# A change to a kernel

A Trainium2 kernel in raw Bass. Each change is traced through the code before it is run; then its result is given, and at the end why.

## The inputs

From the reference program:

~~~python
D_MODEL = 1024
BATCH = 1
SEQ = 256
DEPTH = 2
DEC_BATCH = 8
DEC_SEQ = 4
PAST_LEN = 1024
PAGE_SIZE = 128
HEAD_DIM = 64
N_HEADS = D_MODEL // HEAD_DIM
H_SB = N_HEADS // 2
H_MOBA = N_HEADS - H_SB
MOBA_BLOCK = 256
MOBA_TOPK = 3
NSA_HQ = N_HEADS
NSA_HKV = 4
NSA_GROUP = NSA_HQ // NSA_HKV
CMP_BLOCK = 32
CMP_STRIDE = 16
CMP_HIDDEN = 256
SLC_BLOCK = 64
SLC_TOPK = 16
WINDOW = 512
D_FF = ((8 * D_MODEL + 3 * 256 - 1) // (3 * 256)) * 256
ROPE_THETA = 10000.0
NORM_EPS = 1e-6
SB_QBLOCK = 128
GATHER_QBLOCK = 16
N_EVEN = (DEPTH + 1) // 2
N_ODD = DEPTH // 2
EVEN_IN = 3 * N_HEADS * HEAD_DIM
ODD_IN = NSA_HQ * HEAD_DIM + 6 * NSA_HKV * HEAD_DIM + 3 * NSA_HQ
NEG_BIG = -1e30
FORCE_SCORE = 1e9
kernel_name = 'hybrid_stickbreak_moba_nsa_step'
_drawn_inputs = setup_inputs
def setup_inputs(seed: int = 0) -> dict:
    key = jax.random.key(seed)
    ks = jax.random.split(key, 24)
    n_pages = PAST_LEN // PAGE_SIZE
    n_pool = (5 * DEC_BATCH * n_pages + 3) // 4
    win_eff = min(WINDOW, PAST_LEN)
    f32 = jnp.float32
    def nrm(k, shape, scale=1.0):
        return jax.random.normal(k, shape, f32) * scale
    def gain(k, shape):
        return 1.0 + 0.02 * jax.random.normal(k, shape, f32)
    page_table = jax.random.permutation(ks[0], n_pool)[:DEC_BATCH * n_pages].reshape(DEC_BATCH, n_pages).astype(jnp.int32)
    return {
        'x_prompt': nrm(ks[1], (BATCH, SEQ, D_MODEL)),
        'x_sample': nrm(ks[2], (DEC_BATCH, DEC_SEQ, D_MODEL)),
        'cache_kv0': nrm(ks[3], (N_EVEN, n_pool, PAGE_SIZE, 2, N_HEADS, HEAD_DIM)),
        'cache_kv1': nrm(ks[4], (N_ODD, n_pool, PAGE_SIZE, 4, NSA_HKV, HEAD_DIM)),
        'state_win': nrm(ks[5], (N_ODD, DEC_BATCH, win_eff, 2, NSA_HKV, HEAD_DIM)),
        'page_table': page_table,
        'g_mix0': gain(ks[6], (N_EVEN, D_MODEL)),
        'w_in0': nrm(ks[7], (N_EVEN, D_MODEL, EVEN_IN), D_MODEL ** -0.5),
        'g_q0': gain(ks[8], (N_EVEN, HEAD_DIM)),
        'g_k0': gain(ks[9], (N_EVEN, HEAD_DIM)),
        'w_out0': nrm(ks[10], (N_EVEN, N_HEADS * HEAD_DIM, D_MODEL), (N_HEADS * HEAD_DIM) ** -0.5),
        'g_mix1': gain(ks[11], (N_ODD, D_MODEL)),
        'w_in1': nrm(ks[12], (N_ODD, D_MODEL, ODD_IN), D_MODEL ** -0.5),
        'g_q1': gain(ks[13], (N_ODD, HEAD_DIM)),
        'g_k1': gain(ks[14], (N_ODD, 3, HEAD_DIM)),
        'cmp_pe': nrm(ks[15], (N_ODD, 2, CMP_BLOCK, HEAD_DIM), 0.1),
        'cmp_w1': nrm(ks[16], (N_ODD, 2, CMP_BLOCK * HEAD_DIM, CMP_HIDDEN), (CMP_BLOCK * HEAD_DIM) ** -0.5),
        'cmp_w2': nrm(ks[17], (N_ODD, 2, CMP_HIDDEN, HEAD_DIM), CMP_HIDDEN ** -0.5),
        'w_out1': nrm(ks[18], (N_ODD, NSA_HQ * HEAD_DIM, D_MODEL), (NSA_HQ * HEAD_DIM) ** -0.5),
        'g_ffn': gain(ks[19], (DEPTH, D_MODEL)),
        'w_gu': nrm(ks[20], (DEPTH, D_MODEL, 2 * D_FF), D_MODEL ** -0.5),
        'w_down': nrm(ks[21], (DEPTH, D_FF, D_MODEL), D_FF ** -0.5),
    }
def setup_inputs(seed=0):
    import zlib
    import numpy as np
    out = dict(_drawn_inputs(seed))
    spreads = {}
    factors = {'g_mix0': 2.722,
     'g_q0': 8.0,
     'g_k0': 5.224,
     'g_mix1': 2.819,
     'g_q1': 8.0,
     'g_k1': 4.141,
     'g_ffn': 2.985,
     'cmp_pe': 4.449}
    for name, (base, spread) in spreads.items():
        noise = np.random.default_rng([zlib.crc32(name.encode()), seed]).standard_normal(out[name].shape)
        drawn = base * np.exp(spread * noise) if base else spread * noise
        out[name] = __import__('jax').numpy.asarray(drawn.astype(out[name].dtype))
    for name, factor in factors.items():
        out[name] = (out[name] * factor).astype(out[name].dtype)
    return out
~~~

## The kernel

This version passes the check below. Parts that the changes do not touch are left out, as marked.

~~~python
from contextlib import ExitStack
import concourse.bass as bass
from concourse import mybir
import numpy as np
F32 = mybir.dt.float32
I32 = mybir.dt.int32
ALU = mybir.AluOpType
ACT = mybir.ActivationFunctionType
AX = mybir.AxisListType.X
P = 128
D = 1024
KD = D // P
TP, NB, NQ = 256, 8, 4
# ... lines 14 to 17 left out
HD, NH, NKV = 64, 16, 4
# ... lines 19 to 26 left out
NCS = PAST // 16 - 1
NCP = TP // 16 - 1
CH = 256
# ... lines 30 to 38 left out
NG, XB, XW = NCS // 3, 5, 170
# ... lines 40 to 47 left out
def constants():
# ... lines 49 to 64 left out
    co, si = np.cos(ang).astype(np.float32), np.sin(ang).astype(np.float32)
# ... lines 66 to 90 left out
def trunk(nc, off, x_prompt, x_sample, cache_kv0, cache_kv1, state_win, page_table, w_in0, w_out0, w_in1, w_out1,
# ... lines 92 to 94 left out
    with ctx:
        def sb(name, cols, dt=F32, rows=P):
            return ctx.enter_context(nc.sbuf_tensor(name, [rows, cols], dt))
        def sem(name):
            return ctx.enter_context(nc.semaphore(name))
        hT = sb("hT", KD * T)[:].rearrange("p (k t) -> p k t", t=T)
        xT = sb("xT", KD * T)[:].rearrange("p (k t) -> p k t", t=T)
        oT = xT
        y_early = xT.rearrange("p k t -> p (k t)")[:, 0:2 * 512].rearrange("p (t n) -> p t n", t=2)
        ring_t = sb("ring", SLOTS * SLOTW)
        ring = ring_t[:].rearrange("p (s n) -> p s n", s=SLOTS)
        narrow = ring_t[:].rearrange("p (s n) -> p s n", n=NARROW)
        proj_t = sb("proj", 3 * N0)
        proj = proj_t[:].rearrange("p (t n) -> p t n", t=3)
# ... lines 109 to 114 stand in the diff
        big = sb("big", 2 * 8 * 512)
        KT = big[:].rearrange("p (b i n) -> p b i n", b=2, i=8)
        actT = big[:, 0:FT * T].rearrange("p (f t) -> p f t", t=T)
        XS = [big[:, i * 8 * XW:(i + 1) * 8 * XW].rearrange("p (o n) -> p o n", o=8) for i in range(XB)]
# ... lines 119 to 124 left out
        R = sb("rows", 4 * RW)[:].rearrange("p (r n) -> p r n", r=4)
        pq = sb("pq", 2944)
# ... lines 127 to 130 left out
        KR = [x.rearrange("p (h o n) -> p h o n", h=NKV, o=8)
# ... lines 132 to 137 left out
        tsum = [big[:, FT * T:FT * T + HK * HT], qT.rearrange("p k t -> p (k t)")[:, 0:HK * HT], pq[:, 0:HK * HT],
                proj_t[:, 3 * N0 - HK * HT:3 * N0]]
        tsum = [x.rearrange("p (k n) -> p k n", k=HK) for x in tsum]
        hidp = pq[:, 2304:2304 + 4 * 64].rearrange("p (j n) -> p j n", j=4)
# ... lines 142 to 148 stand in the diff
        gc = sb("gc", 4 * KD)
        gr = sb("gr", 6 * HD)
        pec = sb("pec", 32)
        cb = sb("cb", 4)
        rt = sb("rt", 3)
        rst = R[:, 3, 0:T]
        smp_t = sb("smp", 2 * P)
        smp = smp_t[:].rearrange("p (b n) -> p b n", b=2)
        pages = sb("pages", NB * NPG, I32, 1)
        ss = sb("ss", 3 * 28)[:].rearrange("p (t n) -> p t n", t=3)
        gates = sb("gates", 3 * 48)[:].rearrange("p (t n) -> p t n", t=3)
        gp = sb("gp", NH * 6)[:].rearrange("p (h n) -> p h n", h=NH)
        gs = sb("gs", 12)[:].rearrange("p (g n) -> p g n", g=4)
        st = sb("st", 96)
        osm = sb("osm", 2 * HD)[:].rearrange("p (b n) -> p b n", b=2)
        ps = [ctx.enter_context(nc.psum_tensor(f"ps{i}", [P, 512], F32)) for i in range(8)]
# ... lines 165 to 174 left out
        s_gain, s_io, s_const, s_kv, s_out, s_w1 = (sem(n) for n in ("s_gain", "s_io", "s_const", "s_kv", "s_out", "s_w1"))
# ... lines 176 to 191 left out
        a_e, a_w, a_t = [sem(f"pexp{i}") for i in L2], [sem(f"pweights{i}") for i in L2], [sem(f"pturned{i}") for i in L2]
        a_te, a_pv, a_oe = [sem(f"pkept{i}") for i in L2], [sem(f"pvdone{i}") for i in L2], [sem(f"pokept{i}") for i in L2]
# ... lines 194 to 198 left out
        r_w, r_t, r_te = [sem(f"dweights{i}") for i in L2], [sem(f"dturned{i}") for i in L2], [sem(f"dkept{i}") for i in L2]
# ... lines 200 to 203 left out
        c_b, c_x, c_h, c_he, c_w, c_we = (sem(n) for n in ("cmp_weights_summed", "cmp_data_summed", "cmp_hidden", "cmp_silu", "cmp_out", "cmp_kept"))
        c_a, c_y, s_w2 = sem("cmp_doubled"), sem("cmp_combined"), sem("cmp_last_weights")
        c_g = sem("cmp_second_data_summed")
        p_h, p_he, p_w, p_we = (sem(n) for n in ("pcmp_hidden", "pcmp_silu", "pcmp_out", "pcmp_kept"))
        m_s, m_m, m_e, m_w = (sem(n) for n in ("pcs_scores", "pcs_shifted", "pcs_exp", "pcs_weights"))
# ... lines 209 to 235 left out
        w1_h = cmp_w1[0].rearrange("k (i p) n -> p k i n", p=P)
# ... lines 237 to 377 left out
        def cmp_out(u, si, n):
            return ps[2 * (u % 2) + si // 2][:, (si % 2) * 169:(si % 2) * 169 + n]
# ... lines 380 to 386 left out
        def _(sp):
            n_first = off["group"][0]
            sp.dma_start(ct[:, 0:n_first], consts[:, 0:n_first]).then_inc(s_io, 16)
            for t in range(2):
                sp.dma_start(proj[:, t, 0:D], x_prompt[0, t * P:(t + 1) * P, :]).then_inc(s_io, 16)
            sp.dma_start(proj[0:TS, 2, 0:D], x_sample.rearrange("b q d -> (b q) d")).then_inc(s_io, 16)
            sp.dma_start(gc[:], gcol).then_inc(s_gain, 16)
            def late_constants():
# ... lines 395 to 398 left out
                sp.dma_start(w2[:, :, :, :], cmp_w2[0].rearrange("k (h p) n -> p k h n", p=P)).then_inc(s_const, 16)
            for name, _, _ in plan:
# ... lines 401 to 404 left out
                if kind == "w1r":
                    sp.wait_ge(t_p[0], 12)
                    sp.wait_ge(s_kv, 48)
                    for t in range(2):
                        sp.dma_start(proj[:, t, 0:8 * CH].rearrange("p (i n) -> p i n", n=CH),
                                     w1_h[:, 0, 8 * t:8 * t + 8, :]).then_inc(s_w1, 16)
# ... lines 411 to 456 left out
                for dst, src in jobs:
                    if isinstance(src, tuple):
                        c, b, pg, part = src
# ... lines 460 to 466 left out
            sp.dma_start(yp[0][:, 512:1024], proj[:, 0, 512:1024]).then_inc(s_io, 16)
            sp.wait_ge(y_d, 1)
            sp.dma_start(yp[1][:, 512:1024], proj[:, 1, 512:1024]).then_inc(s_io, 16)
            sp.wait_ge(y_e, 4)
            sp.wait_ge(y_d, 2)
            sp.dma_start(y_sample.rearrange("b q d -> (b q) d"), proj[0:TS, 2, 0:D]).then_inc(s_io, 16)
            sp.wait_ge(s_io, 64 + 16 * 5)
        @block.tensor
        def _(pe):
            mm = nc.tensor.matmul
# ... lines 477 to 492 left out
            def mean_cols(i):
                pe.wait_ge(n_ac, i + 1)
                mm(ps[7][:, 0:T], C("mean"), sqT[:, 0, :], start=True, stop=True).then_inc(n_ps, 1)
# ... lines 496 to 521 left out
            def turn_qk(l, which):
                for i in which:
# ... lines 524 to 535 left out
                    cols = [c + j * P for j in range(4)] if c is not None else [1536, 1664, 2048, 2176]
# ... lines 537 to 540 left out
            def prompt0():
                def scores(j):
# ... lines 543 to 551 left out
                    for e in range(2):
                        mm(s[e][:, P:3 * P], q[e][:, P:2 * P], k[e][:, 0:2 * P], start=True, stop=True).then_inc(a_s[0], 1)
                def turn_w(h):
                    pe.wait_ge(a_w[0], h + 1)
                    if h >= 2:
                        pe.wait_ge(a_te[0], h - 1)
                    for j in range(3):
                        last = turn(ps[2 + h % 2][:, j * P:(j + 1) * P], R[:, 3, (h % 2) * 384 + j * P:(h % 2) * 384 + (j + 1) * P])
                    last.then_inc(a_t[0], 1)
                def values(j):
                    pe.wait_ge(a_te[0], 2 * j + 2)
# ... lines 563 to 631 left out
            def turn_weights0(g, i):
                if i == 0:
                    pe.wait_ge(r_w[0], 2 * (g + 1))
# ... lines 635 to 643 left out
                last.then_inc(r_t[0], 1)
# ... lines 645 to 739 left out
            def second(kp):
                pe.wait_ge(c_he, 2 * kp + 2)
                if kp >= 1:
                    pe.wait_ge(c_we, kp)
                if backs_before[kp]:
                    pe.wait_ge(v_e[0], backs_before[kp])
                bank = ps[7 if kp < 7 else 0]
                for b2 in range(2):
                    if kp < 4:
                        for par in range(2):
                            for e in range(2):
                                for hf in range(2):
                                    a = b2 * 252 + (2 * e + par) * NCS
                                    last = mm(bank[par * 64:par * 64 + 64, b2 * P + e * NCS:b2 * P + (e + 1) * NCS], w2[:, 0, hf, :],
                                              hid[:, hf, a:a + NCS], start=hf == 0, stop=hf == 1)
                    else:
                        for h in range(NKV):
                            for hf in range(2):
                                a = b2 * 252 + h * NCS
                                last = mm(bank[0:NCS, b2 * KVW + h * HD:b2 * KVW + (h + 1) * HD], hid[:, hf, a:a + NCS], w2[:, 1, hf, :],
                                          start=hf == 0, stop=hf == 1)
                last.then_inc(c_w, 1)
# ... lines 762 to 776 left out
            def product(i, part):
                kp, hf, si, u = i // 8, i // 4 % 2, i % 4, i // 4
                s, n = PRODUCTS[si], 169 if kp % 4 == 0 else 168
                if part == 0:
                    if i == 0:
                        pe.wait_ge(r_ps[0], 5)
                        pe.wait_ge(r_sg, 5)
                        pe.wait_ge(s_w1, 32)
                    if i == 32:
                        pe.wait_ge(s_w1, 64)
                    if i == 36:
                        pe.wait_ge(s_w2, 32)
                    if i in (2, 3, 34, 35, 38, 39):
                        pe.wait_ge(c_b, 2 * (kp // 4 + hf * (kp == 4)) + si - 1)
                    if si == 0 and u >= 2:
                        pe.wait_ge(c_y, u - 1)
                    if hf == 0:
# ... lines 794 to 803 stand in the diff
                kv = j // 2
                q = [qT[64 * e:64 * e + 64, j, :] for e in range(2)]
                for br in range(2):
                    k = [kT[64 * e:64 * e + 64, 4 * br + kv, :] for e in range(2)]
                    for e in range(2):
                        mm(ps[2 * e + br][:, 0:P], q[e][:, 0:P], k[e][:, 0:P], start=True, stop=True)
                    for e in range(2):
                        last = mm(ps[2 * e + br][:, P:3 * P], q[e][:, P:2 * P], k[e][:, 0:2 * P], start=True, stop=True)
                        if br == 1:
                            last.then_inc(a_s[1], 1)
            def compress_prompt():
                NW = NKV * 16 - 1
# ... lines 816 to 822 left out
                def turn_hidden(k):
                    pe.wait_ge(p_he, 2 * k + 1)
                    for hf in range(2):
                        last = turn(ps[7 - k][:, hf * 64:hf * 64 + NW], hid_rows[0:NW, k, hf * P:(hf + 1) * P], NW)
# ... lines 827 to 832 left out
                products(1, 0, 4)
                turn_qk(1, (9,))
# ... lines 835 to 847 stand in the diff
                        last = mm(ps[4][0:NCP, h * HD:(h + 1) * HD], hidp[:, 2 + hf, h * 16:h * 16 + NCP], w2[:, 1, hf, :],
                                  start=hf == 0, stop=hf == 1)
                last.then_inc(p_w, 1)
# ... lines 851 to 875 stand in the diff
                    else:
                        pe.wait_ge(m_w, 1)
                    for j in range(4):
# ... lines 879 to 885 stand in the diff
                    pe.wait_ge(m_v, 3)
                    pe.wait_ge(m_k, 1 if j < 4 else 2)
                    o = [ps[7][64 * e:64 * e + 64, 0:TP] for e in range(2)]
                    X = [PTp[:, (2 * j + e) % 4, :] for e in range(2)]
                    for e in range(2):
                        r = 32 * ((2 * j + e) % 4)
                        mm(o[e], vcp[r:r + NCP, kv * HD:(kv + 1) * HD], XC[r:r + NCP, kv * 256:(kv + 1) * 256], start=True, stop=False)
                    for br in range(2):
                        v = NQ1 + (3 + 2 * br) * KVW + kv * HD
                        for e in range(2):
                            mm(o[e], proj[:, 0, v:v + HD], X[e][:, br * 384:br * 384 + 256], start=False, stop=False)
                        for e in range(2):
                            last = mm(o[e][:, P:2 * P], proj[:, 1, v:v + HD], X[e][:, br * 384 + 256:br * 384 + 384],
                                      start=False, stop=br == 1)
# ... lines 900 to 906 stand in the diff
                    if j >= 2:
                        values(j - 1)
                    if j == 2:
                        turn_compressed(1)
                    if j < NH // 2:
# ... lines 912 to 944 left out
            def importance(g):
# ... lines 946 to 948 left out
                mm(ps[4][:, 0:64], C("group"), R[:, 2, (g % 2) * 256:(g % 2) * 256 + 64], start=True, stop=True).then_inc(i_p, 1)
            def turn_weights1(g):
                if g < 3:
                    kept_k1(pe, 2 * g + 3, 5)
                pe.wait_ge(r_w[1], g + 1)
                for i in range(4):
# ... lines 955 to 967 left out
                    last.then_inc(r_t[1], 1)
# ... lines 969 to 1061 left out
        def _(act):
            f = nc.scalar.activation
            def copy(out, in_):
                return f(out, in_, ACT.Copy)
            for j in range(2):
                for t in range(3):
                    act.wait_ge(io_t, 3 * j + t + 1)
                    v = ps[2 * t + j][:, :].rearrange("p (i n) -> p i n", i=4)
                    copy(hT[:, 4 * j:4 * j + 4, t * P:t * P + WT[t]], v[:, :, 0:WT[t]]).then_inc(x_e, 1)
# ... lines 1071 to 1074 left out
            def project_in(l):
# ... lines 1076 to 1086 left out
                for i, n in enumerate(IN_ORDER[l]):
                    w = nin[l][n]
                    b = (i % 2) * 3
                    for t in range(2):
                        act.wait_ge(in_p[l], 3 * i + t + 1)
                        f(proj[:, t, n * 512:n * 512 + w], ps[b + t][:, 0:w], ACT.Copy, scale=rt[:, t:t + 1]).then_inc(in_e[l], 1)
# ... lines 1093 to 1099 left out
                    else:
                        f(proj[0:TS, 2, n * 512:n * 512 + w], ps[b + 2][0:TS, 0:w], ACT.Copy, scale=rt[0:TS, 2:3]).then_inc(in_e[l], 1)
# ... lines 1102 to 1130 left out
            def prompt0():
# ... lines 1132 to 1145 left out
                def keep(h):
                    act.wait_ge(a_t[0], h + 1)
                    if h >= 2:
                        act.wait_ge(a_pv[0], h - 1)
                    copy(PTp[:, h % 2, 0:384], ps[2 + h % 2][:, 0:384]).then_inc(a_te[0], 1)
                def keep_out(h):
                    if h % 2 == 1:
                        act.wait_ge(a_pv[0], h + 1)
                        copy(oT[:, h // 2, 0:TP], ps[4 + (h // 2) % 2][:, 0:TP]).then_inc(a_oe[0], 1)
# ... lines 1155 to 1162 left out
            def keep_k0(lo, hi):
                for cc in range(lo, hi):
                    for p in range(0, 8, 2):
# ... lines 1166 to 1169 left out
                        copy(KT[:, cc % 2, p, :], ps[5 + i % 3][:, :]).then_inc(k_a[0], 1)
                        if (cc, p // 2) in EARLY_TURNS:
                            keep_p0(0, EARLY_TURNS.index((cc, p // 2)))
            def sigmoids0(g):
                act.wait_ge(k_s[0], 64 * (g + 1))
                act.wait_ge(k_n[0], g + 1)
                if g:
                    act.wait_ge(r_t[0], 6 * g)
# ... lines 1178 to 1196 left out
            def keep_p0(g, i):
                y, c0 = i // 3, 4 * (i % 3)
                act.wait_ge(r_t[0], g * 6 + i + 1)
# ... lines 1200 to 1215 left out
            def keep_cmp(kp, g):
# ... lines 1217 to 1221 left out
                for par in range(2):
                    last = copy(KR[b2][par * 64:par * 64 + 64, 2 * i2, :, 32 * half:32 * half + 32],
                                x[:, :, :, par].rearrange("p n o -> p o n"))
                last.then_inc(k_a[1], 1)
            def double(u):
                n = 169 if u // 2 % 4 == 0 else 168
                act.wait_ge(c_h, 4 * (u + 1))
                if u >= 1:
                    act.wait_ge(c_y, u)
# ... lines 1231 to 1242 stand in the diff
                if kp >= 1:
                    act.wait_ge(c_w, kp)
                j = 2 * (kp // 4) + hf
                f(hid[:, hf, :], pq[:, 2048:2048 + 504], ACT.Silu, scale=0.5, bias=cb[:, j:j + 1]).then_inc(c_he, 1)
            def prompt1():
                def probs(h):
                    act.wait_ge(a_m[1], 2 * h + 2)
                    W, b = R[:, h % 3, :], 16 * (h % 3)
                    for j, (lo, hi) in enumerate(((0, 128), (128, 384), (384, 512), (512, 768))):
                        last = f(W[:, lo:hi], W[:, lo:hi], ACT.Exp, scale=SC, bias=st[:, b + 4 + j:b + 5 + j],
# ... lines 1253 to 1263 stand in the diff
                    f(Wc, Wc, ACT.Exp, scale=SC).then_inc(m_e, 1)
                def keep_compressed(half):
                    act.wait_ge(m_t, half + 1)
                    copy(XC[:, half * 512:(half + 1) * 512], ps[6][:, :]).then_inc(m_k, 1)
                def keep_out(h):
                    if h % 2 == 1:
                        act.wait_ge(a_pv[1], h + 1)
                        copy(oT[:, h // 2, 0:TP], ps[7][:, 0:TP]).then_inc(a_oe[1], 1)
                probs(0)
                for h in range(NH):
# ... lines 1274 to 1296 left out
            def keep_k1(b):
                for i in range(0, 6, 2 - b % 2):
# ... lines 1299 to 1301 left out
                    copy(KT[:, b % 2, i, :], ps[6 + i % 2][:, :]).then_inc(k_a[2], 1)
            def keep_p1(g):
                for i in range(4):
                    act.wait_ge(r_t[1], 4 * g + i + 1)
# ... lines 1306 to 1322 left out
            for step in steps:
# ... lines 1324 to 1329 left out
                elif step[0] == "product" and step[2] == 1:
                    u, si = step[1] // 4, step[1] % 4
# ... lines 1332 to 1339 stand in the diff
            squares(1, o_e[0])
            ffn(0)
            squares(2, d_e[0])
            project_in(1)
            for k in range(2):
                act.wait_ge(p_h, 2 * k + 1)
                copy(hid_rows[0:63, k, :], ps[PCMP_BANKS[k]][0:63, 0:CH]).then_inc(p_he, 1)
# ... lines 1347 to 1349 left out
                for hf in range(2):
                    j = 2 * k + hf
                    last = f(hidp[:, j, 0:63], ps[7 - k][:, hf * 64:hf * 64 + 63], ACT.Silu, bias=cb[:, j:j + 1])
                last.then_inc(p_he, 1)
# ... lines 1354 to 1372 left out
            for t in range(2):
                act.wait_ge(io_t, 7 + t)
                copy(y_early[:, t, :], ps[6 + t][:, :]).then_inc(y_e, 1)
            act.wait_ge(s_kv, 48 + 16 * 5 + 16 * NB)
            act.wait_ge(io_t, 9)
            copy(proj[:, 0, 512:1024], ps[0][:, :]).then_inc(y_e, 1)
            act.wait_ge(io_t, 11)
            copy(proj[0:TS, 2, 0:512], ps[2][0:TS, :]).then_inc(y_e, 1)
        @block.vector
        def _(dve):
            v = nc.vector
            chained = [0]
            def link(ins):
                chained[0] += 1
                ins.then_inc(ch, 1)
                dve.wait_ge(ch, chained[0])
# ... lines 1389 to 1407 left out
            def norm_rope(l):
                A, B = R[:, 0, 0:512], R[:, 1, 0:512]
                h0 = 0
                for gi, (n, c, H, g) in enumerate(ROPED[l]):
# ... lines 1412 to 1414 left out
                    for t in range(3):
                        w = WT[t]
                        X = proj[0:w, t, c:c + H * HD]
# ... lines 1418 to 1427 left out
                    for t in range(3):
                        w = WT[t]
                        X = proj[0:w, t, c:c + H * HD].rearrange("p (h d) -> p h d", h=H)
                        a = A[0:w, 0:H * HD].rearrange("p (h d) -> p h d", h=H)
                        b = B[0:w, 0:H * HD].rearrange("p (h d) -> p h d", h=H)
                        co, si = C("cos", t * HD, (t + 1) * HD, w), C("sin", t * HD, (t + 1) * HD, w)
# ... lines 1434 to 1438 left out
                        tt(X, a, b, ALU.add).then_inc(q_d[l], 1)
                        dve.wait_ge(q_d[l], 3 * gi + t + 1)
                    h0 += H
            def prompt0():
# ... lines 1443 to 1458 left out
                def second(h):
                    b, S, K, W, E = views(h)
                    if h < 8:
                        dve.wait_ge(a_g, h + 1)
                        if h >= 2:
                            dve.wait_ge(a_w[0], h - 1)
                        v.tensor_tensor_scan(E[:, 0:128][:, ::-1], K[:, 0:128][:, ::-1], C("notpast")[:, ::-1], 1.0, ALU.mult, ALU.max)
                        link(v.tensor_tensor_scan(E[:, 257:385][:, ::-1], K[:, 256:384][:, ::-1], C("notpast")[:, ::-1], 1.0,
                                                  ALU.mult, ALU.max))
                        v.tensor_tensor_scan(E[:, 129:257][:, ::-1], K[:, 128:256][:, ::-1], zero.broadcast_to([P, 128]),
                                             E[:, 257:258], ALU.mult, ALU.max)
                        tt(S[:, 0:128], S[:, 0:128], C("strict"), ALU.mult)
                        link(tt(S[:, 256:384], S[:, 256:384], C("strict"), ALU.mult))
                        if h >= 2:
                            dve.wait_ge(a_t[0], h - 1)
                        tt(W[:, 0:128], S[:, 0:128], E[:, 1:129], ALU.mult)
                        tt(W[:, 128:384], S[:, 128:384], E[:, 130:386], ALU.mult).then_inc(a_w[0], 1)
                    else:
                        dve.wait_ge(a_e[0], h - 7)
                        link(v.reciprocal(st[:, 8 * b + 6:8 * b + 8], st[:, 8 * b + 4:8 * b + 6]))
                        dve.wait_ge(a_t[0], h - 1)
                        ts(W[:, 0:128], K[:, 0:128], st[:, 8 * b + 6:8 * b + 7], None, ALU.mult)
                        ts(W[:, 128:384], K[:, 128:384], st[:, 8 * b + 7:8 * b + 8], None, ALU.mult).then_inc(a_w[0], 1)
# ... lines 1482 to 1498 left out
            def scores0(g):
                dve.wait_ge(k_s[0], 64 * (g + 1))
                dve.wait_ge(k_n[0], g + 1)
                if g:
                    dve.wait_ge(r_t[0], 6 * g)
# ... lines 1504 to 1517 left out
            def sticks0(g):
# ... lines 1519 to 1524 left out
                tt(G[:, 0:n], G[:, 0:n], E[:, 1:n + 1], ALU.mult).then_inc(r_w[0], 1)
            def soft0(g):
# ... lines 1527 to 1529 left out
                ts(S[:, 0:n], S[:, 0:n], st[:, 45:46], None, ALU.mult).then_inc(r_w[0], 1)
            def pick(l, i):
                H = (8, NKV)[l]
# ... lines 1533 to 1545 left out
            def ffn(l):
# ... lines 1547 to 1560 left out
                def norm_x():
# ... lines 1562 to 1568 left out
                    tt(t[0], b[0][1], b[0][0], ALU.subtract).then_inc(u_x, 1)
                    tt(t[2], b[1][1], b[0][1], ALU.subtract).then_inc(u_x, 1)
                    dve.wait_ge(u_x, NUX * l + 3)
                    tt(t[1], b[1][1], t[0], ALU.subtract).then_inc(u_x, 1)
                    dve.wait_ge(u_x, NUX * l + 5)
                    tt(t[3], b[1][0], t[1], ALU.subtract).then_inc(u_x, 1)
# ... lines 1575 to 1600 left out
                def sum_act(lo, hi):
# ... lines 1602 to 1604 left out
                    tt(t[2], a[1][1], a[0][1], ALU.subtract).then_inc(d_x, 1)
                    tt(t[1], a[1][1], t[0], ALU.subtract).then_inc(d_x, 1)
                    dve.wait_ge(d_x, NDX * l + (3 if lo == 0 else 6))
                    tt(t[3], a[1][0], t[1], ALU.subtract).then_inc(d_x, 1)
# ... lines 1609 to 1642 left out
                for n in range(1, GU_STEPS):
# ... lines 1644 to 1650 left out
                    if n == 6:
                        dve.wait_ge(u_e[l], HK // 2 + 1)
                        tt(tsum[0], act[0][1], act[0][0], ALU.subtract).then_inc(d_x, 1)
# ... lines 1654 to 1670 left out
            def sum_chunks(kp, si):
# ... lines 1672 to 1674 left out
                before = 4 * kp + si - XB
                if before >= 0:
                    dve.wait_ge(c_h, 8 * (before // 4) + 4 + before % 4 + 1)
                X = XS[(4 * kp + si) % XB]
                x = chunk_starts(0)
                a, b, op = chunk_pair(x, s)
                last = tt(X[:, :, 0:84].rearrange("p o (h m) -> p h o m", h=NKV), a, b, op)
                if p == 0:
                    lo, hi = (pec[:, k * 16 + 8 * e:k * 16 + 8 * e + 8].unsqueeze(2) for e in range(2))
                    last = ts(X[:, :, 168:169], lo if s == 0 else hi, -1.0 if s == 2 else 1.0, None, ALU.mult)
# ... lines 1685 to 1699 stand in the diff
                m3 = cmp_out(u, 3, n)
                dve.wait_ge(c_a, u + 1)
                if u >= 1:
                    dve.wait_ge(c_he, u)
                link(tt(s, t, m3, ALU.add))
                tt(yc[:, 0:n, 1], t, m3, ALU.subtract)
# ... lines 1706 to 1710 left out
                tt(yc[:, 0:n, 2], s, twice[:, 1, 0:n], ALU.subtract).then_inc(c_y, 1)
# ... lines 1712 to 1720 left out
            def prompt1():
                dve.wait_ge(g_s, 1)
                for t in range(2):
                    gv = gates[:, t, :].rearrange("p (h r) -> p h r", r=3)
                    for j, br in enumerate(GATE_ORDER):
                        if br:
                            last = v.tensor_copy(gp[:, :, 2 * j + t], gv[:, :, br])
# ... lines 1728 to 1736 stand in the diff
                    two = W[:, 0:768].rearrange("p (r n) -> p r n", r=2)
                    return W, b, ((two[:, :, 0:128], 0, 4, 2), (two[:, :, 128:384], 1, 4, 2))
                def first(h):
                    W, b, parts = views(h)
# ... lines 1741 to 1747 stand in the diff
                    for x, lo, hi, step in parts:
                        last = v.reduce_max(st[:, b + lo:b + hi:step], x, AX)
                    link(last)
                    ts(st[:, b + 4:b + 8], st[:, b:b + 4], -SC, None, ALU.mult).then_inc(a_m[1], 1)
                def second(h):
                    W, b, parts = views(h)
                    dve.wait_ge(a_e[1], h + 1)
                    link(v.reciprocal(st[:, b + 12:b + 16], st[:, b + 8:b + 12]))
                    link(tt(st[:, b + 12:b + 16], st[:, b + 12:b + 16], gp[:, h, 0:4], ALU.mult))
                    for x, lo, hi, step in parts:
                        last = tt(x, x, rep(st[:, b + 12 + lo:b + 12 + hi:step], 2, x.shape[2]), ALU.mult)
# ... lines 1759 to 1766 stand in the diff
                    link(last)
                    link(v.reduce_max(stat, Wc, AX))
                    tt(Wc, Wc, rep(stat, 3, NCP), ALU.subtract).then_inc(m_m, 1)
                def weigh_compressed():
                    dve.wait_ge(m_e, 1)
                    link(v.reduce_sum(stat, Wc, AX))
                    link(v.reciprocal(st[:, 48:80], st[:, 48:80]))
                    x = st[:, 48:80].rearrange("p (q t r) -> p q t r", q=4, t=2)
# ... lines 1775 to 1787 stand in the diff
                for i in range(1, 6, 2):
                    dve.wait_ge(k_p[2], 6 * b + i + 1)
# ... lines 1790 to 1792 left out
            def cmp_rows(g):
# ... lines 1794 to 1796 left out
                if g >= 1:
                    dve.wait_ge(r_w[1], g)
                if g >= 2:
                    dve.wait_ge(r_t[1], 4 * (g - 1))
# ... lines 1801 to 1815 left out
            def rows1(g):
                dve.wait_ge(k_s[1], 12 * (g + 1))
                if g:
                    dve.wait_ge(r_t[1], 4 * g)
# ... lines 1820 to 1836 left out
                ts(W[:, 0:WIN + TS], W[:, 0:WIN + TS], st[:, 49:50], None, ALU.mult).then_inc(r_w[1], 1)
# ... lines 1838 to 1906 left out
            v.tensor_copy(proj[:, 1, 512:1024], ps[1][:, :]).then_inc(y_d, 1)
            dve.wait_ge(io_t, 12)
            v.tensor_copy(proj[0:TS, 2, 512:1024], ps[3][0:TS, :]).then_inc(y_d, 1)
        @block.gpsimd
        def _(pool):
# ... lines 1912 to 1924 left out
            def sum_second(kp):
                pool.wait_ge(k_a[1], 8 * kp + 8)
                pool.wait_ge(k_d[1], 8 * kp + 8)
                for si in range(4):
                    before = 4 * kp + si - XB
                    if before >= 0:
                        pool.wait_ge(c_h, 8 * (before // 4) + 4 + before % 4 + 1)
# ... lines 1932 to 1950 left out
            for t in range(2):
                pool.dma_start(kv[t], proj[:, t, D:N0]).then_inc(s_kv, 16)
            pool.dma_start(kv0_sample[0].rearrange("b q two h d -> (b q) (two h d)"), proj[0:TS, 2, D:N0]).then_inc(s_kv, 16)
# ... lines 1954 to 1963 left out
            for name, _, _ in ringed:
# ... lines 1965 to 1968 left out
                for dst, (c, b, pg, part) in page_jobs_cmp(ring[:, place[name], :], name[1], 1):
                    pool.dma_start(dst, c[page(pool, b, pg), :, part, :].rearrange("g s n -> (g s) n")).then_inc(s_half[place[name]], 16)
# ... lines 1971 to 1981 left out
            for t in range(2):
                rows = slice(t * P, (t + 1) * P)
                pool.dma_start(kv1_prompt[0, 0, rows].rearrange("p k h d -> p (k h d)"), proj[:, t, NQ1:NQ1 + 4 * KVW]).then_inc(s_kv, 16)
                pool.dma_start(win_prompt[0, 0, rows].rearrange("p k h d -> p (k h d)"), proj[:, t, NQ1 + 4 * KVW:NQ1 + 6 * KVW]).then_inc(s_kv, 16)
            pool.dma_start(kv1_sample[0].rearrange("b q k h d -> (b q) (k h d)"), proj[0:TS, 2, NQ1:NQ1 + 4 * KVW]).then_inc(s_kv, 16)
            for b in range(NB):
                pool.dma_start(flat_win[b, WIN - NQ:WIN, :], proj[b * NQ:(b + 1) * NQ, 2, NQ1 + 4 * KVW:NQ1 + 6 * KVW]).then_inc(s_kv, 16)
# ... lines 1989 to 1998 left out
            for h in range(NH):
                kvh = h // 4
                kp, e, s = kvh // 2, kvh % 2, h % 2
# ... lines 2002 to 2008 stand in the diff
                pool.wait_ge(m_v, j)
            for name, _, _ in slim:
                for _, freed, value in freed_before(name):
                    pool.wait_ge(freed, value)
                for dst, (c, b, pg, part) in page_jobs1(narrow[:, place[name], :], *name)[NPG // 2:]:
                    pool.dma_start(dst, c[page(pool, b, pg), :, part, :].rearrange("g s n -> (g s) n")).then_inc(s_half[place[name]], 16)
# ... lines 2015 to 2018 left out
_OUTS = [(1, TP, D), (NB, NQ, D), (1, 1, TP, 2, NH, HD), (1, NB, NQ, 2, NH, HD), (1, 1, TP, 4, NKV, HD),
         (1, NB, NQ, 4, NKV, HD), (1, 1, TP, 2, NKV, HD), (1, NB, WIN, 2, NKV, HD)]
# ... lines 2021 to 2041 left out
~~~

## The check

Each version is built for the chip and then run in the instruction-level simulator with its race detector on. The run must end, and the outputs must be finite and agree with the reference within bounds. A version can fail by a data race, a semaphore race, a deadlock, NaN or inf, wrong values, a read of memory that it has not written, or a refusal by the build. The simulator fills memory that was never written with NaN and refuses most reads of bytes that still belong to an earlier tile.

## Change 1, to the kernel above

~~~diff
--- before.py
+++ after.py
@@ -109,6 +109,12 @@
         def w1s(s, o):
             t, c = ((0, o), (2, o), (o // 4, 8 + o % 4), (1, o))[s]
             return proj[:, t, c * CH:(c + 1) * CH]
+        def w1v(s, o, hf):
+            if s in (1, 2):
+                return w1s(s, o)[:, hf * P:(hf + 1) * P]
+            if hf == 1:
+                return w1s(s, o)[:, 0:P]
+            return R[:, 1 if s == 0 else 0, o * P:(o + 1) * P]
         qT = sb("qT", KD * T)[:].rearrange("p (k t) -> p k t", t=T)
         kT = sb("kT", KD * T)[:].rearrange("p (k t) -> p k t", t=T)
         x2T, sqT = qT, kT
@@ -142,7 +148,7 @@
         hid_rows = pq[:, 1024:1024 + 2 * CH].rearrange("p (k n) -> p k n", k=2)
         kc = sb("kc", NB * 2 * NCS)[:].rearrange("p (b i n) -> p b i n", b=NB, i=2)
         vc = sb("vc", NB * KVW)[:].rearrange("p (b n) -> p b n", b=NB)
-        kcp = sb("kcp", NKV * NCP)[:].rearrange("p (h n) -> p h n", h=NKV)
+        kcp = sb("kcp", NKV * 2 * NCP)[:].rearrange("p (h e n) -> p h e n", h=NKV, e=2)
         vcp = sb("vcp", KVW)
         w2 = sb("w2", 4 * HD)[:].rearrange("p (k h n) -> p k h n", k=2, h=2)
         ct = sb("ct", sum(n for _, n in off.values()))
@@ -794,10 +800,20 @@
                         pe.wait_ge(c_x, 4 * kp + si + 1)
                         pe.wait_ge(c_g, 4 * kp + si + 1)
                 for o in range(4 * part, 4 * part + 4):
-                    last = mm(cmp_out(u, si, n), w1s(s, o)[:, hf * P:(hf + 1) * P], XS[(4 * kp + si) % XB][:, o, 0:n],
+                    w = w1s(s, o)[:, hf * P:(hf + 1) * P] if kp < 4 else w1v(s, o, hf)
+                    last = mm(cmp_out(u, si, n), w, XS[(4 * kp + si) % XB][:, o, 0:n],
                               start=o == 0, stop=o == 7)
                 if part == 1:
                     last.then_inc(c_h, 1)
+            def compressed_scores():
+                pe.wait_ge(p_we, 1)
+                pe.wait_ge(p_he, 2)
+                for j in range(NH // 2):
+                    for t in range(2):
+                        a = (j // 2 * 2 + t) * 4 * NCP + j % 2 * 2 * NCP
+                        last = mm(ps[7][:, a:a + 2 * NCP], qT[:, j, t * P:(t + 1) * P],
+                                  kcp[:, j // 2, :, :], start=True, stop=True)
+                last.then_inc(m_s, 1)
             def prompt_scores(j):
                 if j >= 1:
                     pe.wait_ge(a_m[1], 4 * j - 1)
@@ -835,13 +851,15 @@
                 products(1, 4, 12)
                 turn_qk(1, (10,))
                 products(1, 12, 16)
+                pe.wait_ge(p_he, 2)
                 pe.wait_ge(t_e[1], 11)
+                for dh in range(2):
+                    for hf in range(2):
+                        last = mm(ps[4][dh * 64:dh * 64 + 64, 256:256 + NW], w2[:, 0, hf, :], hidp[:, hf, 0:NW], start=hf == 0, stop=hf == 1)
+                last.then_inc(p_w, 1)
                 prompt_scores(0)
                 turn_hidden(1)
-                pe.wait_ge(p_he, 2)
-                for dh in range(2):
-                    for hf in range(2):
-                        mm(ps[5][dh * 64:dh * 64 + 64, 0:NW], w2[:, 0, hf, :], hidp[:, hf, 0:NW], start=hf == 0, stop=hf == 1)
+                compressed_scores()
                 pe.wait_ge(p_he, 4)
                 for h in range(NKV):
                     for hf in range(2):
@@ -851,25 +869,13 @@
             def prompt1():
                 def turn_w(h):
                     pe.wait_ge(a_w[1], h + 1)
-                    if h >= 1:
-                        pe.wait_ge(a_te[1], h)
                     W = R[:, h % 3, :]
                     for br in range(2):
+                        if h >= 1:
+                            pe.wait_ge(a_te[1], 2 * h - 1 + br)
                         for j in range(3):
                             last = turn(ps[4 + br][:, j * P:(j + 1) * P], W[:, br * 384 + j * P:br * 384 + (j + 1) * P])
-                    last.then_inc(a_t[1], 1)
-                def compressed_scores():
-                    pe.wait_ge(p_we, 1)
-                    for e in range(2):
-                        if e == 1:
-                            pe.wait_ge(m_s, 1)
-                        for j in range(NH // 2):
-                            for t in range(2):
-                                h = 2 * j + e
-                                a = (h // 4 * 2 + t) * 4 * NCP + h % 4 * NCP
-                                last = mm(ps[6][:, a:a + NCP], qT[64 * e:64 * e + 64, j, t * P:(t + 1) * P],
-                                          kcp[64 * e:64 * e + 64, j // 2, :], start=True, stop=True)
-                        last.then_inc(m_s, 1)
+                        last.then_inc(a_t[1], 1)
                 def turn_compressed(half):
                     if half:
                         pe.wait_ge(m_k, 1)
@@ -879,7 +885,7 @@
                         last = turn(ps[6][:, j * P:(j + 1) * P], R[:, 3, (4 * half + j) * P:(4 * half + j + 1) * P])
                     last.then_inc(m_t, 1)
                 def values(j):
-                    pe.wait_ge(a_te[1], 2 * j + 2)
+                    pe.wait_ge(a_te[1], 4 * j + 4)
                     if j >= 1:
                         pe.wait_ge(a_oe[1], j)
                     kv = j // 2
@@ -900,7 +906,6 @@
                             if br == 1:
                                 last.then_inc(a_pv[1], 1)
                 prompt_scores(1)
-                compressed_scores()
                 for j in range(NH // 2 + 1):
                     if 1 <= j and j + 1 < NH // 2:
                         prompt_scores(j + 1)
@@ -1231,12 +1236,18 @@
                 f(twice[:, 0, 0:n], cmp_out(u, 0, n), ACT.Copy, scale=2.0)
                 f(twice[:, 1, 0:n], cmp_out(u, 1, n), ACT.Copy, scale=2.0)
                 copy(half_sum[0][:, 0:n], cmp_out(u, 2, n)).then_inc(c_a, 1)
-            def load_value_weights(hf):
-                cols = slice(hf * P, (hf + 1) * P)
-                act.wait_ge(c_h, 28 + 4 * hf)
+            def load_value_block(t):
+                if t == 0:
+                    act.wait_ge(r_w[0], 3)
+                else:
+                    act.wait_ge(r_t[0], 9)
+                act.dma_start(R[:, 1 - t, 0:8 * P].rearrange("p (i n) -> p i n", n=P),
+                              w1_h[:, 1, 8 * t:8 * t + 8, 0:P]).then_inc(s_w1, 16)
+            def load_second_half():
+                act.wait_ge(c_h, 28)
                 for t in range(2):
-                    act.dma_start(proj[:, t, 0:8 * CH].rearrange("p (i n) -> p i n", n=CH)[:, :, cols],
-                                  w1_h[:, 1, 8 * t:8 * t + 8, cols]).then_inc((s_w1, s_w2)[hf], 16)
+                    act.dma_start(proj[:, t, 0:8 * CH].rearrange("p (i n) -> p i n", n=CH)[:, :, 0:P],
+                                  w1_h[:, 1, 8 * t:8 * t + 8, P:2 * P]).then_inc(s_w2, 16)
             def silu_cmp(u):
                 kp, hf = u // 2, u % 2
                 act.wait_ge(c_y, u + 1)
@@ -1253,11 +1264,12 @@
                                  accum_out=st[:, b + 8 + j:b + 9 + j])
                     last.then_inc(a_e[1], 1)
                 def keep(h):
-                    act.wait_ge(a_t[1], h + 1)
+                    act.wait_ge(a_t[1], 2 * h + 1)
                     if h >= 4:
                         act.wait_ge(a_pv[1], h - 3)
                     X = PTp[:, h % 4, :]
-                    copy(X[:, 0:384], ps[4][:, 0:384])
+                    copy(X[:, 0:384], ps[4][:, 0:384]).then_inc(a_te[1], 1)
+                    act.wait_ge(a_t[1], 2 * h + 2)
                     copy(X[:, 384:768], ps[5][:, 0:384]).then_inc(a_te[1], 1)
                 def exp_all_compressed():
                     act.wait_ge(m_m, 1)
@@ -1332,8 +1344,10 @@
                     if si == 1 and u >= 1:
                         silu_cmp(u - 1)
                     if si == 3:
-                        if u in (6, 7):
-                            load_value_weights(u - 6)
+                        if u in (4, 5):
+                            load_value_block(u - 4)
+                        if u == 6:
+                            load_second_half()
                         double(u)
                         if u == 15:
                             silu_cmp(15)
@@ -1685,15 +1699,20 @@
                 last.then_inc(c_x, 1)
             def sum_w1(k, hf=0):
                 cols = slice(hf * P, (hf + 1) * P) if k else slice(0, CH)
+                raw = slice(0, P) if k else cols
                 def part(t, c):
+                    if k and not hf and c < 8:
+                        return R[:, 1 - t, c * P:(c + 4) * P].rearrange("p (i n) -> p i n", n=P)
+                    return proj[:, t, c * CH:(c + 4) * CH].rearrange("p (i n) -> p i n", n=CH)[:, :, raw]
+                def total(t, c):
                     return proj[:, t, c * CH:(c + 4) * CH].rearrange("p (i n) -> p i n", n=CH)[:, :, cols]
                 dve.wait_ge(s_w2 if hf else s_w1, 32 if hf else 32 * (k + 1))
                 if k:
                     dve.wait_ge(c_h, 28 + 4 * hf)
-                tt(part(2, 0), part(0, 0), part(1, 0), ALU.add)
-                tt(part(2, 4), part(0, 4), part(1, 4), ALU.add).then_inc(c_b, 1)
-                tt(part(0, 8), part(0, 0), part(1, 0), ALU.subtract)
-                tt(part(1, 8), part(0, 4), part(1, 4), ALU.subtract).then_inc(c_b, 1)
+                tt(total(2, 0), part(0, 0), part(1, 0), ALU.add)
+                tt(total(2, 4), part(0, 4), part(1, 4), ALU.add).then_inc(c_b, 1)
+                tt(total(0, 8), part(0, 0), part(1, 0), ALU.subtract)
+                tt(total(1, 8), part(0, 4), part(1, 4), ALU.subtract).then_inc(c_b, 1)
             def combine(u):
                 n = 169 if u // 2 % 4 == 0 else 168
                 t, s = half_sum[0][:, 0:n], half_sum[1][:, 0:n]
@@ -1728,9 +1747,14 @@
                         else:
                             last = ts(gp[:, :, 2 * j + t], gv[:, :, br], C("cmpany", t, t + 1), None, ALU.mult)
                 link(last)
-                def keep_prompt_compression():
-                    dve.wait_ge(p_w, 1)
-                    v.tensor_copy(kcp[:, :, :], ps[5][:, 0:NKV * 16].rearrange("p (h n) -> p h n", h=NKV)[:, :, 0:NCP])
+                link(v.memset(kcp[:, :, :, :], 0.0))
+                dve.wait_ge(p_w, 1)
+                for e in range(2):
+                    last = v.tensor_copy(kcp[e * 64:e * 64 + 64, :, e, :],
+                                         ps[4][e * 64:e * 64 + 64, 256:256 + NKV * 16].rearrange("p (h n) -> p h n", h=NKV)[:, :, 0:NCP])
+                last.then_inc(p_we, 1)
+                def keep_values_compression():
+                    dve.wait_ge(p_w, 2)
                     v.tensor_copy(vcp[0:NCP, :], ps[4][0:NCP, 0:KVW]).then_inc(p_we, 1)
                 def views(h):
                     W, b = R[:, h % 3, :], 16 * (h % 3)
@@ -1741,7 +1765,7 @@
                     A, B = ps[2 * (h % 2)], ps[2 * (h % 2) + 1]
                     dve.wait_ge(a_s[1], h + 1)
                     if h >= 3:
-                        dve.wait_ge(a_t[1], h - 2)
+                        dve.wait_ge(a_t[1], 2 * (h - 2))
                     tt(W[:, 0:384], A[:, 0:384], C("causal"), ALU.add)
                     tt(W[:, 384:768], B[:, 0:384], C("causal"), ALU.add).then_inc(a_m[1], 1)
                     dve.wait_ge(a_m[1], 2 * h + 1)
@@ -1759,8 +1783,8 @@
                     last.then_inc(a_w[1], 1)
                 stat = st[:, 48:80].rearrange("p (b r) -> p b r", b=8)
                 def shift_compressed():
-                    dve.wait_ge(m_s, 2)
-                    s4 = ps[6][:, 0:32 * NCP].rearrange("p (b r n) -> p b r n", b=8, r=4)
+                    dve.wait_ge(m_s, 1)
+                    s4 = ps[7][:, 0:32 * NCP].rearrange("p (b r n) -> p b r n", b=8, r=4)
                     for t in range(2):
                         mask = C("cmpcausal", t * NCP, (t + 1) * NCP).unsqueeze(1).unsqueeze(1).broadcast_to([P, 4, 4, NCP])
                         last = tt(Wc[:, t::2], s4[:, t::2], mask, ALU.add)
@@ -1775,13 +1799,13 @@
                     link(tt(x, x, gp[:, :, 4:6].rearrange("p (q r) t -> p q t r", q=4), ALU.mult))
                     tt(Wc, Wc, rep(stat, 3, NCP), ALU.mult).then_inc(m_w, 1)
                 first(0)
-                keep_prompt_compression()
                 for h in range(NH):
                     if h + 1 < NH:
                         first(h + 1)
-                    second(h)
                     if h == 0:
                         shift_compressed()
+                        keep_values_compression()
+                    second(h)
                     if h == 1:
                         weigh_compressed()
             def keep_k1(b):
@@ -2002,7 +2026,7 @@
                 last = nc.gpsimd.tensor_copy(qb1[e * 64:e * 64 + 64, :, kp, h * NQ:(h + 1) * NQ],
                                              qT[s * 64:s * 64 + 64, h // 2, TP:T].rearrange("p (b q) -> p b q", q=NQ))
             last.then_inc(qb_d[1], 1)
-            pool.wait_ge(p_we, 1)
+            pool.wait_ge(p_we, 2)
             pool.wait_ge(qb_d[1], 1)
             for j in range(1, 4):
                 nc.gpsimd.tensor_copy(vcp[32 * j:32 * j + NCP, :], vcp[0:NCP, :]).then_inc(m_v, 1)
~~~

### Trace

1. Hunks in diff order.
 - `w1v` adds a second address map for the value weights: R rows 0 and 1, and proj columns 0:P.
 - `kcp` doubles to `[NKV, 2, NCP]`.
 - `product` uses `w1v` for kp >= 4. `compressed_scores` moves, uses ps[7], and bumps `m_s` once.
 - The key output moves from ps[5] to ps[4] columns 256:319 and increments `p_w`.
 - `turn_w` and `keep` split `a_t[1]` and `a_te[1]` into two counts a head.
 - `load_value_block` and `load_second_half` replace `load_value_weights`; `sum_w1` reads from R.
 - DVE clears and fills kcp early and keeps vcp later. The waits on `a_t[1]`, `m_s` and `p_we` change.

2. Value weights, first half. Block t lands in `R[:, 1 - t, 0:8 * P]`. `w1v` reads row 1 for s=0 (proj t=0 before) and row 0 for s=3 (t=1 before). The DVE's `part(t, c)` with c in {0, 4} reads `R[:, 1 - t, c * P:(c + 4) * P]`. All three agree. Width 1024 fits, since `turn_compressed` already reads R row 3 up to 8*128.

3. Value weights, second half. Columns P:2P of w1 land in proj columns 0:P of chunks 0 to 7 after `c_h >= 28`. That count means units 0 to 6 are done. Unit 7 (kp=3, hf=1) still reads columns P:2P of the key weights, so the bytes are disjoint. The hf=0 totals also go to columns 0:P, but in (2, 0..7), (0, 8..11) and (1, 8..11), which the DMA does not touch. The hf=1 totals go to P:2P after `c_h >= 32`, when unit 7 is finished. `w1v` at hf=1 gives 0:P for s=0 and 3, and P:2P for s=1 and 2. Correct.

4. Do the counts of `s_w1` mix? The first 32 come from SP. ACT issues block 0 at u=4, after `double(3)` waited for `c_h` 16, and PE had waited for 32 before product 0. The next 32 make 64, awaited in full by PE at i=32 and by DVE. `s_w2` gets 32 from two DMAs and is awaited in full. No partial count is used.

5. Are R rows 1 and 0 free when the DMAs write? The waits are `r_w[0] >= 3` and `r_t[0] >= 9`. `sticks0(1)` ends with `tt(G, G, E[:, 1:n+1])` and `r_w`, which is the third increment if sticks0 precedes soft0; six turns a group make 9 the end of the first three turns of g=1, the y=0 weights. That fits G in row 0, but the row assignments are left out. Neither wait is likely circular: no printed line shows a circle. The last R read is unit 14; DVE passes it through `combine` before its later norm work.

6. kcp contents. `memset` clears all 120 columns and is linked; then rows 0:64 fill e=0 and rows 64:128 fill e=1, and the last copy bumps `p_we`. The matmul contracts 128 rows of `qT[:, j]` with a block-diagonal operand of 30 columns, the other head's half being zero times finite values. The column start is (j//2*2+t)*60 + (j%2)*30, plus 15e. The old one with h=2j+e was (h//4*2+t)*60 + (h%4)*15, which is the same. The top column is 480, within 512. Growth is 240 bytes per partition, and the total cannot be formed.

7. Bank ps[4] for the keys. PE waits for `p_he` 2 and `t_e[1]` 11, and now writes before `turn_hidden(1)`, which waits for `p_he` 3. Could ACT still be reading the second hidden product, `ps[PCMP_BANKS[1]]`, in ps[4]? The tuple is left out. `prompt_scores(0)` wrote ps[0..3] before that same wait, so the second entry is one of 4 to 7. If it is 4, the bank collides; if 5, the move from ps[5] to ps[4] is exactly what the earlier position requires. No printed line shows a collision.

8. Later ps[4] writers. The value outputs follow `compressed_scores`, which waits for `p_we` 1, so the DVE read of the keys is over. `turn_w(0)` waits for `a_w[1]` 1 from `second(0)`, which DVE issues after `keep_values_compression`; `second(0)` has links after that copy. The two dh groups lie in different quadrants, so their `start` flags do not clear each other, as the Trainium skill's PSUM page states.

9. Bank ps[7]. Its earlier content is `turn_hidden(0)`, read by the ACT silu that gives `p_he` 2, and `compressed_scores` waits for that. The next writer is `values(0)`, which waits for `m_v` 3. Pool gives `m_v` only after `p_we` 2, and DVE gives `p_we` 2 after `shift_compressed`, whose ps[7] reads are linked. The WAR is closed, and vcp is ready too.

10. Progress. DVE waits for `p_w` 1, which PE issues before `prompt_scores(0)` and anything needing DVE's work behind that wait. PE then needs `p_we` 1, already given. DVE `first(0)` and `first(1)` need `a_s` 1 and 2, both from `prompt_scores(0)`. `shift_compressed` needs `m_s` 1 and the keep needs `p_w` 2; PE reaches both before `prompt_scores(1)` waits for `a_m` 3. ACT `exp_all_compressed` needs `m_m`, now issued earlier. No cycle appears.

11. Counts per head. `keep(h)` waits for `a_t` 2h+1, then 2h+2. `turn_w(h)` waits for `a_te` 2h-1 for ps[4] and 2h for ps[5], the two copies of head h-1. `values(j)` needs head 2j+1: 2(2j+1)+2 = 4j+4. `first(h)` overwrites the row of head h-3: 2(h-3)+2 = 2(h-2). For h=15 that is 26, reachable out of 32. Any further user of these semaphores is left out.

12. Weighing. The new reads, banks and counts close on the printed lines. The riskiest accesses are the value blocks in R, held by `r_w[0]` 3 and `r_t[0]` 9, and the early ps[4] write, whose ordering rests partly on the left-out `PCMP_BANKS`. The ps[7] reuse closes through `pool.wait_ge(p_we, 2)` and `m_v`. The forecast is a pass.

Verdict before the run: it passes the check (chance of passing: 80 in 100).

### Result

The version passed the check. It also gave the right result on a Trainium2 chip.

## Why change 1 passed

A near version failed with a data race:

~~~text
PsumBankConflict: PSUM bank conflict (core 0): PE WRITE(ps4) and the earlier DVE READ(ps4) both use PSUM bank 4, partitions 0-31, and nothing orders them: the earlier instruction is DVE instruction #1038 and engine PE is only synchronized with DVE instructions through #1037.
Prior Instruction I-14491 : DVE TensorCopy wait:S[pcmp_out]>=2 out=[dt.float32@vcp_set:[[256, 15], [1, 256]]] in=[dt.float32@ps4_set:[[512, 15], [1, 256]]]  update:S[pcmp_kept]++1
[cut]
~~~

From that version to this one:

~~~diff
--- before.py
+++ after.py
@@ -1805,7 +1805,6 @@
                     if h == 0:
                         shift_compressed()
+                        keep_values_compression()
                     second(h)
-                    if h == 0:
-                        keep_values_compression()
                     if h == 1:
                         weigh_compressed()
~~~

The easiest place to break is PSUM bank 4. DVE's `keep_values_compression` reads it with `v.tensor_copy(vcp[0:NCP, :], ps[4][0:NCP, 0:KVW])`, and PE's `turn_w(0)` then overwrites it with `turn(ps[4 + br]...)` at br = 0. For head 0 the `a_te[1]` wait is skipped (`if h >= 1`), so only `pe.wait_ge(a_w[1], h + 1)` holds PE back. That count comes from `second(0)`, at `last.then_inc(a_w[1], 1)`.

The changed loop calls `keep_values_compression()` before `second(h)`. The increment therefore follows the copy on DVE, and the linked instructions of `second(0)` stand between them.

The near version differs only in calling the copy after `second(0)`. Its message names the vcp copy: wait `pcmp_out` >= 2, 15 rows by 256 columns, DVE #1038. PE is ordered with DVE only through #1037, likely the end of `second(0)`. The copy's own `p_we` increment does not order this PE write.

The deciding rule comes from the code: a wait on `a_w[1]` covers only the DVE work before its increment. The message shows the bank conflict. The skill's PSUM page says that two engines on one bank and quadrant at once raise a hardware error. The near version on a chip: not run.

The trace in hindsight. Step 8 decided it: "`second(0)`, which DVE issues after `keep_values_compression`" is the very order that the near version reverses. 

Recounted: `m_s` rises once, the score columns end at 450 + 30 = 480, `values(j)` waits for 4j + 4, and `first(15)` waits for 26 of 32.

Step 5 inferred the rows freed by `r_w[0]` 3 and `r_t[0]` 9 from left-out assignments. Step 7 left `PCMP_BANKS` open. Step 7 names the wait on `t_e[1]` 11, but the line that raises it is left out. The simulator pass shows no race, conflict or deadlock there, without revealing those lines; the chip run adds a right result.

To carry over. When a PSUM evacuation is moved among other work on its engine, find the next writer of that bank and check that the semaphore it waits on is raised after the evacuation, above all for the first trip, where reuse waits are skipped.
